# A change to a kernel

A Trainium2 kernel in raw Bass. Each change is traced through the code before it is run; then its result is given, and at the end why.

## The inputs

From the reference program:

~~~python
D_MODEL = 1024
BATCH = 1
SEQ = 1024
DEPTH = 4
DEC_BATCH = 8
DEC_SEQ = 1
PAST_LEN = 1024
PAGE_SIZE = 128
N_MIXERS = 3
N_RET = (DEPTH + 2) // 3
N_DIFF = (DEPTH + 1) // 3
N_LRU = DEPTH // 3
RET_HEADS = 4
RET_DK = 256
RET_DV = 512
RET_QK = RET_HEADS * RET_DK
RET_V = RET_HEADS * RET_DV
RET_CHUNK = 128
DIFF_HEADS = 8
DIFF_DK = 64
DIFF_DV = 2 * DIFF_DK
DIFF_QK = DIFF_HEADS * 2 * DIFF_DK
DIFF_V = DIFF_HEADS * DIFF_DV
Q_BLOCK = 128
LRU_WIDTH = 1536
LRU_BLOCKS = 12
LRU_BW = LRU_WIDTH // LRU_BLOCKS
CONV_W = 4
LRU_C = 8.0
NORM_EPS = 1e-6
kernel_name = 'hybrid_ret_diffattn_rglru_step'
~~~

The reference program's inputs, by name, type and shape:

~~~text
x_prompt: float32 [1, 1024, 1024]
x_sample: float32 [8, 1, 1024]
state_ret: float32 [2, 8, 4, 256, 512]
cache_k: float32 [1, 80, 128, 8, 128]
cache_v: float32 [1, 80, 128, 8, 128]
page_table: int32 [8, 8]
state_lru_h: float32 [1, 8, 1536]
state_lru_conv: float32 [1, 8, 3, 1536]
norm_g: float32 [4, 1024]
ret_w_in: float32 [2, 1024, 6144]
ret_w_out: float32 [2, 2048, 1024]
diff_w_in: float32 [1, 1024, 4096]
diff_q_gain: float32 [1, 64]
diff_k_gain: float32 [1, 64]
diff_lam_q1: float32 [1, 64]
diff_lam_k1: float32 [1, 64]
diff_lam_q2: float32 [1, 64]
diff_lam_k2: float32 [1, 64]
diff_sub_gain: float32 [1, 128]
diff_w_out: float32 [1, 1024, 1024]
lru_w_in: float32 [1, 1024, 3072]
lru_conv_w: float32 [1, 4, 1536]
lru_conv_b: float32 [1, 1536]
lru_wa: float32 [1, 12, 128, 128]
lru_ba: float32 [1, 1536]
lru_wx: float32 [1, 12, 128, 128]
lru_bx: float32 [1, 1536]
lru_lambda: float32 [1, 1536]
lru_w_out: float32 [1, 1536, 1024]
~~~

## The kernel

This version passes the check below. Parts that the changes do not touch are left out, as marked.

~~~python
from contextlib import ExitStack
import math
import numpy as np
import concourse.bass as bass
from concourse import mybir
P = 128
D_MODEL = 1024
SEQ = 1024
NS = 8
T = SEQ + NS
KT = D_MODEL // P
CHUNKS = [(0, 384), (384, 384), (768, 264)]
# ... lines 13 to 18 left out
RH, RDK, RDV = 4, 256, 512
# ... lines 20 to 27 left out
LRU_W, LRU_B = 1536, 12
LRU_IN, LRU_OUT = 24, 16
# ... lines 30 to 100 left out
UNIT_AT = [0, RET_UNITS, RET_UNITS + DIFF_IN + DIFF_OUT, RET_UNITS + DIFF_IN + DIFF_OUT + LRU_IN + LRU_OUT]
RAW_AT = UNIT_AT
FILL_AT = [0, 3, 5, 8]
# ... lines 104 to 107 left out
def trunk(nc, A, LAYERS=4):
    ctx = ExitStack()
    with ctx:
# ... lines 111 to 157 left out
        held = {x: sem(f"held_{x}") for x in ("sp", "pe", "dve")}
# ... lines 159 to 162 left out
        def load_w(sp, raw, j, src, kt=KT, held_wait=False):
# ... lines 164 to 168 left out
        def split_hi(act, unit, raw, j, kt=KT, q=None):
            act.wait_ge(w_loaded[j % 2], raw.half(j) * 16 + 16)
            act.wait_ge(unit_ps, ps_val(unit.at(j), 2) - 2 * NC_ if q is None else out_ps(unit, q))
# ... lines 172 to 176 left out
        def split_lo(pool, unit, j, kt=KT):
# ... lines 178 to 198 left out
        def unit_chunk(pe, unit, j, c, f, kt=KT, ks=None, new_h=False, q=None):
# ... lines 200 to 203 left out
            if ks[0] == 0:
                if c == 0:
                    pe.wait_ge(w_lo, w_val(unit, j, 0))
                pe.wait_ge(unit_ev, (ev_val(unit.at(j), c) if q is None else out_ev(unit, q)) - 2)
            out = (unit_bank(j, c) if q is None else bank[q % 2])[:, 0:w]
# ... lines 209 to 224 left out
        def half_of(f, part):
            if part is None or part in (0, 1):
                return range((part or 0) * FILL_K[f] // 2, FILL_K[f] if part is None else (part + 1) * FILL_K[f] // 2)
# ... lines 228 to 273 left out
        def norm_dve(dve, ch, layer, c, part=None, beside=None):
# ... lines 275 to 277 left out
            for k in half_of(f, part):
# ... lines 279 to 283 left out
                if beside is not None:
                    beside(k)
# ... lines 286 to 394 left out
        def input_dve(dve, ch):
# ... lines 396 to 405 left out
            for c in range(NC_):
                norm_dve(dve, ch, 0, c, beside=lambda k: add_pair(c + 1, k - 4) if k >= 4 and c + 1 < NC_ else None)
        def output_parts(layers):
            y_st = sem("y_st")
            q_end = UNIT_AT[layers - 1] + [RET_UNITS, DIFF_IN + DIFF_OUT, LRU_IN + LRU_OUT, RET_UNITS][layers - 1]
# ... lines 411 to 451 left out
        def rsqrt(dve, ch, x, scale, y, t, last_sem=None):
# ... lines 453 to 458 left out
            for n in range(3):
# ... lines 460 to 462 left out
                if n < 2 or last_sem is None:
# ... lines 464 to 544 left out
                    sp.wait_ge(r_g_st[i], 16 * 6 * (n - 1) + 16)
                sp.wait_ge(r_os_st, 16 * (n - 1) + 16)
                return
            for x in (r_o, r_su):
                sp.wait_ge(x, done(8 * n - 1))
            sp.wait_ge(r_so, done(2 * n - 1))
            sp.wait_ge(r_S_st, 16 * n + 16)
        def ret_end_wait(sp, lay):
            n = RH * (lay // 3 + 1)
            sp.wait_ge(r_fo, n + 1)
            for i in range(2):
                sp.wait_ge(r_on_st[i], 16 * 4 * n + 16)
                sp.wait_ge(r_g_st[i], 16 * 6 * n + 16)
            sp.wait_ge(r_os_st, 16 * n + 16)
            sp.wait_ge(r_S_st, 16 * n + 16)
            for i in range(4):
                sp.wait_ge(r_sst[i], 16 * 2 * n + 16)
            sp.wait_ge(r_te, RTR * n + 1)
        def out_sp(sp, lay, wout, U, R, fills, stage_wait, loaded=0, after=None, late_wait=None):
            st = stage_of(lay)
            for x, (f, k0) in enumerate(fills):
                kt = FILL_K[f]
                raw = Pos(R + 8 * x)
                if x == 0:
                    for j in range(2):
                        if j >= loaded:
                            load_w(sp, raw, j, w_block(wout, k0 * P, kt, j * P), kt)
                        if stage_wait is not None:
                            stage_wait(sp, lay, j)
                            stage_load(sp, st, f, k0, j)
                    if after is not None:
                        after(sp)
                for j in range(2 if x == 0 else 0, KT):
                    if j == 3:
                        sp.wait_ge(h_raw, fill_tiles(f, 0) + FILL_K[f])
                        stage_load(sp, st, f, k0, 2)
                    if j == 4 and x + 1 < len(fills):
                        sp.wait_ge(h_raw, fill_tiles(f, 1) + FILL_K[f])
                        if late_wait is not None:
                            late_wait(sp, lay)
                        stage_load(sp, st, *fills[x + 1], 0)
                        sp.wait_ge(h_raw, fill_tiles(f, 2) + FILL_K[f])
                        stage_load(sp, st, *fills[x + 1], 1)
                    load_w(sp, raw, j, w_block(wout, k0 * P, kt, j * P), kt)
        def stage_of(lay):
            al = arena()
            if lay == 2:
                al.at = LRU_STAGE
                return al.take(2, KT, WMAX)
            return al.take(2, 2, KT, WMAX)
        def out_square_buf(lay):
            al = arena()
            if lay != 2:
                al.take(2, 2, KT, WMAX)
            return al.take(2, WMAX)
        def out_pe(pe, lay, U, fills, last_layer):
            for x, (f, k0) in enumerate(fills):
                unit = Pos(U + 8 * x)
                final = x + 1 == len(fills) and not last_layer
                wave = final or x + 1 < len(fills)
                kt = FILL_K[f]
                for q, (j, c) in enumerate(out_order(wave)):
                    if final and (j, c) == (KT - 2, 1):
                        unit_chunk(pe, unit, j, c, f, kt, range(0, kt // 2), q=q)
                        norm_pe(pe, lay + 1, 0)
                        unit_chunk(pe, unit, j, c, f, kt, range(kt // 2, kt), q=q)
                    elif final and (j, c) == (KT - 1, 2):
                        unit_chunk(pe, unit, j, c, f, kt, range(0, kt // 4), q=q)
                        norm_pe(pe, lay + 1, 1)
                        unit_chunk(pe, unit, j, c, f, kt, range(kt // 4, kt), q=q)
                    else:
                        unit_chunk(pe, unit, j, c, f, kt, new_h=(j == 0), q=q)
                if final:
# ... lines 618 to 624 left out
        def out_act(act, lay, U, R, fills, last_layer, beside=None, begun=False):
            sqb = out_square_buf(lay)
            sqn = KT * NC_ * (lay + 1)
            for x, (f, k0) in enumerate(fills):
                unit, raw = Pos(U + 8 * x), Pos(R + 8 * x)
                more = x + 1 < len(fills)
                final = not more and not last_layer
                nf = fills[x + 1][0] if more else FILL_AT[lay + 1] if final else None
                if x == 0:
                    if not begun:
# ... lines 635 to 638 left out
                for q, (j, c) in enumerate(out_order(more or final)):
# ... lines 640 to 650 left out
                    if x == 0 and beside is not None and q in beside:
                        beside[q](act)
                    if nf is None:
# ... lines 654 to 680 left out
        def out_dve(dve, ch, lay, U, fills, last_layer, scale, beside=None, begun=False):
            st, sqb = stage_of(lay), out_square_buf(lay)
            sqn = KT * NC_ * (lay + 1)
            if not begun and lay not in (0, 3):
                clear_sums(dve, ch, lay)
            for x, (f, k0) in enumerate(fills):
                unit = Pos(U + 8 * x)
                more = x + 1 < len(fills)
                final = not more and not last_layer
                nf = fills[x + 1][0] if more else None
                if x == 0:
                    if not begun:
                        stage_dve(dve, st, f, 0, scale)
                        if lay in (0, 3):
                            clear_sums(dve, ch, lay)
                    stage_dve(dve, st, f, 1, scale, 0)
                for q, (j, c) in enumerate(out_order(more or final)):
                    residual_dve(dve, unit, q, j, c, final, sqb, sqn)
                    sqn += final
                    if q in FILL_BEHIND:
                        stage_dve(dve, st, f, FILL_BEHIND[q][0], scale, FILL_BEHIND[q][1])
                    if x == 0 and beside is not None and q in beside:
                        beside[q](dve, ch)
                    if more and (j, c) in ((KT - 1, 0), (KT - 1, 1)):
                        stage_dve(dve, st, nf, c, scale, 0)
                    if more and (j, c) == (KT - 2, 1):
                        stage_dve(dve, st, nf, 0, scale, 1)
                    if final and (j, c) in WAVE_TILES:
                        norm_dve(dve, ch, lay + 1, 0, WAVE_TILES[j, c])
                if final:
                    norm_dve(dve, ch, lay + 1, 1)
                    norm_dve(dve, ch, lay + 1, 2)
        def out_pool(pool, lay, U, fills, last_layer, beside=None):
            for x, (f, k0) in enumerate(fills):
                unit = Pos(U + 8 * x)
                for j in range(1 if x else 0, KT - 1):
                    split_lo(pool, unit, j + 1, FILL_K[f])
                    if x == 0 and beside is not None and j + 1 in beside:
                        beside[j + 1]()
                if x + 1 < len(fills) or not last_layer:
                    nf = fills[x + 1][0] if x + 1 < len(fills) else FILL_AT[lay + 1]
# ... lines 722 to 727 left out
        def ret_pe(pe, lay):
            f = FILL_AT[lay]
            def head(h, first):
                unit, raw, n1, n8, ntr = ret_places(lay, h)
                for s in range(36):
# ... lines 733 to 772 left out
                    if s in SREAD_AT:
                        g = SREAD_AT.index(s)
                        if g == 0:
                            pe.wait_ge(r_qz, done(n1.at(0)))
                            pe.wait_ge(r_fs, prior(n1.at(0)))
# ... lines 778 to 783 left out
                    if 0 <= t < NBLK:
                        if t == 0:
                            pe.wait_ge(unit_ev, ev_val(unit.at(7), 2))
                            pe.wait_ge(r_fo, prior(n1.at(0)))
# ... lines 788 to 792 left out
                    if t == 10:
# ... lines 794 to 796 left out
                        pe.wait_ge(r_fs, done(n1.at(0)))
# ... lines 798 to 804 left out
        def ret_act(act, lay):
            j_ = lay // 3
            def head(h, first):
                unit, raw, n1, n8, ntr = ret_places(lay, h)
                n2, n4, n6 = (Pos(x * RH * j_, h, x) for x in (2, 4, 6))
                for s in range(36):
# ... lines 811 to 816 left out
                    if j < 2:
                        if s == 0:
                            act.wait_ge(r_fo, prior(n1.at(0)))
# ... lines 820 to 825 left out
                    else:
                        t = s - 24
                        act.wait_ge(r_g_st[t % 2], n6.at(t // 2) * 16 + 16)
# ... lines 829 to 833 left out
                    for b in (range(4) if s == 12 else range(4, NS) if s == SREAD_AT[0] + 1 else []):
                        act.wait_ge(r_sst[b % 4], n2.at(b // 4) * 16 + 16)
                        act.wait_ge(r_so, prior(n2.at(0)) if b < 4 else done(n2.at(0)))
# ... lines 837 to 853 left out
                    for b in SUP_AT.get(s, ()):
                        act.wait_ge(r_hc, n1.at(0) * 16 + 16)
                        act.wait_ge(r_sld[b % 4], n2.at(b // 4) * 16 + 16)
# ... lines 857 to 868 left out
                    if s == SREAD_AT[1]:
                        act.wait_ge(r_so, done(n2.at(1)))
                        act.wait_ge(r_srs, prior(n1.at(0)))
                        act.activation(sjunk, RB[:, :], ACT.Square, accum_out=ssq).then_inc(r_ssq, 1)
                    if s == SREAD_AT[1] + 1:
                        act.wait_ge(r_srs, done(n1.at(0)))
                        act.wait_ge(r_fin, prior(n1.at(0)))
# ... lines 876 to 880 left out
                act.wait_ge(r_fo, done(n1.at(0)))
# ... lines 882 to 886 left out
        def ret_dve(dve, ch, lay):
            ch.link(nc.vector.memset(qz, 0.0))
            with dve.Fori(0, RH) as h:
                unit, raw, n1, n8, ntr = ret_places(lay, h)
                n2 = Pos(2 * RH * (lay // 3), h, 2)
                ch.loop(h, 0, RCH)
                for s in range(36):
                    if 1 <= s <= 18:
# ... lines 895 to 897 left out
                        if s == 1:
                            dve.wait_ge(r_hc, n1.at(0) * 16 + 16)
# ... lines 900 to 910 left out
                    if 0 <= t - 1 < NBLK:
                        r = t - 1
                        dve.wait_ge(r_st, done(n8.at(r)))
                        if r == 0:
                            dve.wait_ge(r_S_st, n1.at(0) * 16 + 16)
# ... lines 916 to 925 left out
                    if 0 <= t < NBLK:
                        dve.wait_ge(r_sc, done(n8.at(t)))
                        nc.vector.tensor_tensor(sdT[:, t % 2, :], SC[:, 0:P], decT, ALU.mult).then_inc(r_sd, 1)
                        if t == 0:
                            dve.wait_ge(unit_ev, ev_val(unit.at(7), 2))
                            dve.wait_ge(r_so, prior(n2.at(0)))
# ... lines 932 to 937 left out
                    for b in SUP_AT.get(s, ()):
                        dve.wait_ge(r_vld[b % 4], n2.at(b // 4) * 16 + 16)
# ... lines 940 to 945 left out
                    if s == SREAD_AT[1]:
                        dve.wait_ge(r_ssq, done(n1.at(0)))
                        dve.wait_ge(r_fs, prior(n1.at(0)))
                        rsqrt(dve, ch, ssq, 1.0 / RDV, s_r, nts, r_srs)
                    if t == 11:
                        dve.wait_ge(r_fin, done(n1.at(0)))
                        dve.wait_ge(r_os_st, n1.at(0) * 16 + 16)
# ... lines 953 to 1018 left out
        class Round:
            def __init__(self, i, proj, attn, dyn):
# ... lines 1021 to 1026 left out
                self.n1, self.n2, self.n3, self.n6, self.n9 = (pos(0, x) for x in (1, 2, 3, 6, 9))
# ... lines 1028 to 1030 left out
        def diff_rounds(eng, body, ch=None, then=None):
            body(Round(0, True, False, False))
            if then is not None:
                then()
            with eng.Fori(1, DH) as i:
                if ch is not None:
                    ch.loop(i, 1, DCH_PER)
                body(Round(i, True, True, True))
            if ch is not None:
# ... lines 1040 to 1126 left out
        def diff_pe(pe):
            def body(r):
# ... lines 1129 to 1145 left out
                def probs(tb, half):
                    if half == 0:
                        pe.wait_ge(d_pc, done(r.p8.at(tb)))
                    if tb == 2:
                        pe.wait_ge(d_ss, done(r.p1.at(0)))
                    if tb == 4 and half == 0:
                        pe.wait_ge(d_sv, done(r.p1.at(0)))
                    pe.wait_ge(d_pe, prior(r.p12.at(pidx(tb, half))))
                    for y in range(min(4, tb + 1 - 4 * half)):
                        b = 4 * half + y
                        last = nc.tensor.transpose(DTR[:, y * P:(y + 1) * P], S0[tb % 3][:, b * P:(b + 1) * P],
                                                   ident[:, :])
                    last.then_inc(d_pb, 1)
# ... lines 1159 to 1190 left out
                    nc.tensor.matmul(SWS, scw.to_broadcast([P, P]), se[:, SEQ:T], start=True, stop=True).then_inc(d_wp, 1)
                def value_row(b):
                    k = 8 + b
                    if b == 0:
                        pe.wait_ge(d_sv, done(r.p1.at(0)))
                        pe.wait_ge(d_mx, done(r.p16.at(14)))
                    pe.wait_ge(d_sl[k % 4], r.p4.at(k // 4) * 16 + 16)
                    for p in range(PAGES):
                        j = p % 4
                        last = nc.tensor.matmul(VAC[32 * j:32 * j + NS, :], wexp[:, p, b * NS:(b + 1) * NS],
                                                ring[:, k % 4, p * P:(p + 1) * P], start=(b == 0 and p < 4),
                                                stop=(b == NS - 1 and p >= 4))
                    last.then_inc(d_su, 1)
                def value_chunk(x):
                    c0 = CHUNKS[x][0]
                    if x == 2:
                        pe.wait_ge(unit_ev, ev_val(r.unit.at(-2), x))
                        pe.wait_ge(d_rg, prior(r.p9.at(8)))
                    else:
                        pe.wait_ge(unit_ev, ev_val(r.unit.at(2), x))
                        pe.wait_ge(d_rg, prior(r.n9.at(6)))
                    if r.attn and x == 1:
                        pe.wait_ge(d_mx, done(r.p16.at(15)))
                    if r.attn and x == 0:
                        pe.wait_ge(d_on, done(r.p8.at(7)))
                    for b, w in blocks_of(x):
                        if b < NBLK:
                            o = b * P - c0
                            last = nc.tensor.transpose(VTR[x][:, o:o + P], hraw[:, x % 2, o:o + w], ident[:, :])
                    last.then_inc(d_t1, 1)
                for s in range(12):
                    if (s >= 2 * NC_ if r.first else r.proj or s < NC_):
# ... lines 1223 to 1229 stand in the diff
                    if r.attn and 3 <= s <= 10:
                        if s == 3:
                            pe.wait_ge(d_rg, done(r.p9.at(8)))
                        values(s - 3)
                    for b in V_AT.get((s, 0), ()) if r.attn else ():
                        value_row(b)
                    if r.attn and s == 11:
                        pe.wait_ge(d_vo, done(r.p1.at(0)))
                        nc.tensor.matmul(OSB, vo, selv, start=True, stop=True).then_inc(d_vs, 1)
                    if r.attn and 6 <= s <= 9:
                        probs(s - 2, 1)
# ... lines 1241 to 1246 stand in the diff
                    if r.attn and s == 3:
                        self_keys()
                    for b in V_AT.get((s, 1), ()) if r.attn else ():
                        value_row(b)
                    if r.attn and s == 5:
                        sample_weights()
                    if r.first and s == 4:
                        pe.wait_ge(d_ld, 16 * 15)
                    if r.proj and 4 <= s <= 9:
                        x = s - 4
                        c0, w = CHUNKS[x % NC_]
                        pe.wait_ge(d_sqd, done(r.n6.at(x)))
                        pe.wait_ge(d_rg, prior(r.n9.at(x)))
                        if r.attn:
                            pe.wait_ge(d_on, done(r.p8.at(s - 3)))
                        nc.tensor.matmul(RG[:, 0:w], blk, ss[:, c0:c0 + w], start=True, stop=True).then_inc(d_sm, 1)
                    if r.proj and s >= 10:
                        value_chunk(s - 10)
                    if r.attn and s == 11:
                        pe.wait_ge(d_dn, done(r.p1.at(0)))
                        pe.wait_ge(d_pe, done(r.p12.at(11)))
                        for half in range(2):
                            for y in range(4):
                                last = nc.tensor.transpose(DB[half][:, y * P:(y + 1) * P], dall[:, 4 * half + y, :],
                                                           ident[:, :])
                            last.then_inc(d_D, 1)
                if r.attn:
                    pe.wait_ge(d_ssq, done(r.p1.at(0)))
                    nc.tensor.matmul(FSB, ones[:, :], osq2, start=True, stop=True).then_inc(d_F, 1)
            diff_rounds(pe, body)
            out_pe(pe, 1, UNIT_AT[1] + 32, [(4, 0)], LAST == 1)
        def diff_act(act):
# ... lines 1279 to 1282 left out
            def body(r):
                i = r.i
                def unit_evac(u):
# ... lines 1286 to 1292 left out
                    elif j < 3:
                        x = u - 3
                        act.wait_ge(d_sm, r.n6.at(x) + 1)
                        act.activation(ss[:, c0:c0 + w], src, ACT.Square).then_inc(d_sqd, 1)
                    else:
                        act.wait_ge(d_t1, prior(r.n3.at(0)) if c < 2 else done(r.n3.at(0)))
                        if c == 0:
                            act.wait_ge(unit_ev, ev_val(r.unit.at(1), 2))
                        if c == 2:
                            if r.attn:
                                act.wait_ge(d_sv, done(r.p1.at(0)))
                            act.wait_ge(d_vss, r.n1.at(0) * 16 + 16)
                            act.activation(vsf, unit_bank(j - 1, c)[:, 256:264], ACT.Copy)
                        act.activation(hraw[:, c % 2, 0:w], src, ACT.Copy).then_inc(unit_ev, 1)
                def value_evac(x):
                    c0 = CHUNKS[x][0]
                    nb = 3 if x < 2 else 2
                    act.wait_ge(d_t1, done(r.p3.at(x) if x == 2 else r.n3.at(x)))
                    if x == 0:
                        act.wait_ge(d_vst, r.n1.at(0) * 16 + 16)
                    act.activation(vf.rearrange("p b d -> p (b d)")[:, c0:c0 + nb * P], VTR[x][:, 0:nb * P], ACT.Copy)\
                       .then_inc(d_rg, 1)
                def probs_evac(tb, half):
                    act.wait_ge(d_pb, done(r.p12.at(pidx(tb, half))))
                    act.wait_ge(d_o, prior(r.p8.at(0)) if tb < 2 else done(r.p8.at(tb - 2)))
                    nb = min(4, tb + 1 - 4 * half)
                    act.activation(pT[tb % 2][:, 4 * half:4 * half + nb, :].rearrange("p b t -> p (b t)"),
                                   DTR[:, 0:nb * P], ACT.Copy).then_inc(d_pe, 1)
                def root_chunk(x):
                    c0, w = CHUNKS[x % NC_]
                    dst = (rq, rk)[x // NC_][:, c0:c0 + w]
                    act.wait_ge(d_sm, r.n6.at(x) + 4)
                    if x in (0, 3):
                        act.wait_ge(d_qk, prior(r.n1.at(0)))
                    act.activation(dst, RG[:, 0:w], ACT.Ln, bias=eps_t[:, 0:1], scale=1.0 / 64).then_inc(d_rg, 1)
                    act.wait_ge(d_rg, done(r.n9.at(x)))
                    act.activation(dst, dst, ACT.Exp, scale=-0.5).then_inc(d_rq, 1)
                for s in range(12):
                    if r.attn and s == 0:
                        value_evac(2)
                        act.preload_act_table_set("exp_and_others")
                    if r.attn and s == 1:
                        act.wait_ge(d_rg, done(r.p9.at(8)))
                        act.dma_start(A["v_rows_prompt"][0, 0, :, bass.ds(i - 1, 1), :]
                                      .rearrange("(b p) a d -> p b (a d)", p=P), vf).then_inc(d_vst, 16)
                        act.dma_start(A["v_cols_sample"][bass.ds(i - 1, 1), :, :].rearrange("a d b -> (a d) b"), vsf)\
                           .then_inc(d_vss, 16)
                    if (s > NC_ if r.first else r.proj or s <= NC_) and s >= 1:
                        unit_evac(s - 1)
                    if s == 4:
# ... lines 1343 to 1349 stand in the diff
                        act.wait_ge(d_o, done(r.p8.at(tb)))
                        if tb == 0:
                            act.wait_ge(d_dx, prior(r.p1.at(0)))
                        if tb % 4 == 0:
# ... lines 1354 to 1359 stand in the diff
                        act.activation(vo, VAC, ACT.Copy).then_inc(d_vo, 1)
                    if r.attn and s == 4:
                        act.wait_ge(d_ss, done(r.p1.at(0)))
                        act.activation(se, se, ACT.Exp, bias=snm, accum_out=sl).then_inc(d_sex, 1)
                    if r.attn and s == 11:
                        act.wait_ge(d_dx, done(r.p1.at(0)))
                        act.activation(drs, dx, ACT.Ln, bias=eps_t[:, 0:1], scale=1.0 / DV).then_inc(d_hr, 1)
                        act.wait_ge(d_hr, done(r.p2.at(0)))
                        act.activation(drs, drs, ACT.Exp, scale=-0.5).then_inc(d_hr, 1)
                    if s % NC_ == 0 and (s >= 2 * NC_ if r.first else r.proj or s == 0):
                        split_hi(act, r.unit, r.unit, s // NC_)
                    if r.last and s == 7:
                        split_hi(act, r.unit, r.unit, 1)
                    if r.attn and 6 <= s <= 9:
                        probs_evac(s - 2, 1)
                    if r.attn and 2 <= s <= 4:
                        c = s - 2
                        c0, w = CHUNKS[c]
                        act.wait_ge(unit_ev, ev_val(r.unit.at(-1), c))
                        act.dma_start(g_d[bass.ds(i - 1, 1), :, c0:c0 + w].rearrange("a p t -> (a p) t"),
                                      dgst[:, c % 2, 0:w]).then_inc(d_gst[c % 2], 16)
                    if r.attn and s < NBLK:
                        W = (s + 1) * P
                        act.wait_ge(d_nm, done(r.p8.at(s)))
                        for m in range(2):
                            x = (S0[s % 3], S1[s % 2])[m][:, 0:W]
                            act.activation(x, x, ACT.Exp, bias=nm2[:, s % 2, m:m + 1],
                                           accum_out=(l8[:, s:s + 1], l1[:, s % 2:s % 2 + 1])[m]).then_inc(d_ex, 1)
                    if r.proj and s == 11:
                        value_evac(0)
                if r.attn:
                    for half in range(2):
                        act.wait_ge(d_D, done(r.p2.at(half)))
# ... lines 1393 to 1408 left out
                if r.proj:
                    act.wait_ge(d_qk, done(r.n1.at(0)))
# ... lines 1411 to 1416 left out
            out_act(act, 1, UNIT_AT[1] + 32, RAW_AT[1] + 32, [(4, 0)], LAST == 1, beside={8: lru_setup_act})
        DCH_PER = 27
        def diff_dve(dve, ch):
# ... lines 1420 to 1454 left out
            def unit_part(r, u):
# ... lines 1456 to 1463 left out
                elif j < 3:
                    x = u - 3
                    dve.wait_ge(d_sqd, done(r.n6.at(x)))
# ... lines 1467 to 1471 left out
            def body(r):
                if r.attn:
                    ch.link(nc.vector.tensor_scalar(strip, strip, 0.5, None, ALU.mult))
                for s in range(12):
# ... lines 1476 to 1505 left out
                    if r.proj and s == 9:
                        dve.wait_ge(d_rq, done(r.n6.at(2)))
# ... lines 1508 to 1528 left out
                    if r.proj and s == 11:
                        dve.wait_ge(d_rq, done(r.n6.at(5)))
                        dve.wait_ge(d_kst, r.n1.at(0) * 16 + 16)
# ... lines 1532 to 1536 left out
            out_dve(dve, ch, 1, UNIT_AT[1] + 32, [(4, 0)], LAST == 1, 0.5, beside={8: lru_setup_dve})
        def diff_pool(pool):
# ... lines 1539 to 1544 left out
            out_pool(pool, 1, UNIT_AT[1] + 32, [(4, 0)], LAST == 1)
# ... lines 1546 to 1553 left out
        lpar = al.take(LRU_B, NPAR + 1)
        lout = al.take(LRU_B, NOUT)
# ... lines 1556 to 1558 left out
        sp_ = [al.take(LRU_B) for _ in range(6)]
# ... lines 1560 to 1566 left out
        l_pr, l_hst, l_ost = sem("l_pr"), sem("l_hst"), sem("l_ost")
        l_oev = sem("l_oev")
        CREDITS += [(x, 1) for x in (l_xc, l_tg, l_at, l_m, l_sq, l_h, l_th, l_pr)] + [(l_gt, 12)]
        CREDITS += [(x, 16) for x in (l_hst,)]
        LU, LF = UNIT_AT[2], FILL_AT[2]
        def lru_at(n):
            return (Pos(LU, n, 2), Pos(0, n, 1), Pos(0, n, 2), Pos(0, n, 3), Pos(0, n, 6))
        def store_states(sp, n):
            sp.wait_ge(l_pr, n + 2)
            sp.dma_start(on_d[bass.ds(n, 1), :, :].rearrange("a p t -> (a p) t"), pb).then_inc(l_hst, 16)
        def gates(sp, n, slot):
            for x, name in enumerate(("lru_wa", "lru_wx")):
                sp.dma_start(wax[:, slot, x, :], A[name][0, bass.ds(n, 1), :, :].rearrange("a c d -> (a c) d"))\
                  .then_inc(l_wl[slot], 16)
        def lru_setup_sp(sp):
            sp.dma_start(lpar.rearrange("p n c -> p (n c)"), A["lru_par"]).then_inc(l_ld, 16)
            gates(sp, 0, 0)
            gates(sp, 1, 1)
        def lru_sp(sp):
            win, wout = A["lru_w_in"][0], A["lru_w_out"][0]
            def weights(n):
                for j in range(2):
                    load_w(sp, Pos(LU, n, 2), j, w_block(win, 0, KT, n * P + j * LRU_W))
            weights(0)
            def block_pair(n, more):
                for x in range(2):
                    if more or x == 0:
                        weights(n + (x + 1))
                        store_states(sp, n + x)
                    if more:
                        gates(sp, n + (x + 2), x)
            with sp.Fori(0, LRU_B // 2 - 1) as i:
                block_pair(i * 2, True)
            block_pair(LRU_B - 2, False)
            sp.wait_ge(l_hst, 16 * (LRU_B - 2) + 16)
            for c in range(2):
                stage_load(sp, stage_of(2), 6, 0, c)
            out_sp(sp, 2, wout, LU + LRU_IN, LU + LRU_IN, [(6, 0), (7, KT)], None, late_wait=lru_stage_wait)
        def lru_stage_wait(sp, lay):
            store_states(sp, LRU_B - 1)
            sp.wait_ge(l_hst, 16 * LRU_B + 16)
            sp.wait_ge(l_ost, 16)
        def lru_pe(pe):
            def block(n, slot, pair, first=False):
                unit, n1, n2, n3, n6 = lru_at(n)
                for s in range(6):
                    if not (first and s < NC_):
                        unit_chunk(pe, unit, s // NC_, s % NC_, LF)
                    if s == 4:
                        pe.wait_ge(l_set, 1)
                        pe.wait_ge(l_xc, done(n1.at(0)))
                        pe.wait_ge(l_wl[slot], pair * 32 + 32)
                        pe.wait_ge(l_tg, prior(n6.at(0)))
                        for c in range(NC_):
                            c0, w = CHUNKS[c]
                            for x in range(2):
                                nc.tensor.matmul(bank[2 + 3 * x + c][:, 0:w], wax[:, slot, x, :], xcv[:, c0:c0 + w],
                                                 start=True, stop=True).then_inc(l_gt, 1)
            block(0, 0, 0, True)
            block(1, 1, 0)
            with pe.Fori(1, LRU_B // 2) as i:
                block(i * 2, 0, i)
                block(i * 2 + 1, 1, i)
            out_pe(pe, 2, LU + LRU_IN, [(6, 0), (7, KT)], LAST == 2)
        def lru_setup_act(act):
            act.wait_ge(l_z, 1)
            act.activation(sp_[1], sp_[1], ACT.Exp).then_inc(l_z, 1)
        def lru_act(act):
            def block(n, first=False, last=False):
                unit, n1, n2, n3, n6 = lru_at(n)
                def g_tanh(c):
                    c0, w = CHUNKS[c]
                    act.wait_ge(unit_ps, ps_val(unit.at(1), c))
                    act.wait_ge(l_pr, prior(n1.at(0)))
                    act.activation(lg[:, c0:c0 + w], unit_bank(1, c)[:, 0:w], ACT.Tanh, scale=0.5).then_inc(l_th, 1)
                if not first:
                    split_hi(act, unit, unit, 1)
                act.wait_ge(l_xc, prior(n1.at(0)))
# ... lines 1645 to 1649 left out
                        act.activation(xs8, unit_bank(0, c)[:, wp:w], ACT.Copy)
                    act.activation(xpad[:, 3 + c0:3 + c0 + wp], unit_bank(0, c)[:, 0:wp], ACT.Copy).then_inc(unit_ev, 1)
                split_hi(act, unit, unit, 2)
                g_tanh(0)
                g_tanh(1)
                if last:
                    g_tanh(2)
                    fill_high(act, FILL_AT[2] + 1, 0)
                    return
                gates_act(n, g_tanh)
                act.wait_ge(unit_ev, ev_val(unit.at(1), 2))
            def gates_act(n, g_tanh=None):
                unit, n1, n2, n3, n6 = lru_at(n)
                for c in range(NC_):
                    c0, w = CHUNKS[c]
                    for x in range(2):
                        act.wait_ge(l_gt, n6.at(2 * c + x) + 13)
                        act.activation((gtr, gti)[x][:, c0:c0 + w], bank[2 + 3 * x + c][:, 0:w], ACT.Tanh, scale=0.5,
                                       bias=lp[:, LBA + x:LBA + x + 1]).then_inc(l_tg, 1)
                act.wait_ge(l_tg, done(n6.at(5)))
                act.wait_ge(l_h, prior(n1.at(0)))
                act.activation(ga, gtr, ACT.Exp, scale=lp[:, LNY:LNY + 1], bias=lp[:, LNY:LNY + 1])
                act.activation(gtr, gtr, ACT.Tanh, scale=lp[:, LY:LY + 1], bias=lp[:, LY:LY + 1]).then_inc(l_at, 1)
                if g_tanh is not None:
                    g_tanh(2)
                act.wait_ge(l_m, done(n1.at(0)))
                act.activation(gm, gm, ACT.Sqrt, scale=0.25).then_inc(l_sq, 1)
            block(0, True)
            with act.Fori(1, LRU_B - 1) as n:
                block(n)
            block(LRU_B - 1, last=True)
            def tail(act):
                gates_act(LRU_B - 1)
# ... lines 1683 to 1689 stand in the diff
            lam, z, s, q, p, neg = sp_
            ch.link(nc.vector.tensor_copy(lam, lpar[:, :, LY]))
            ch.link(nc.vector.tensor_scalar(neg, lam, -1.0, None, ALU.mult))
            nc.vector.tensor_tensor(z, lam, neg, ALU.min).then_inc(l_z, 1)
            dve.wait_ge(l_z, 2)
            ch.link(nc.vector.tensor_scalar(s, z, 2.0, None, ALU.add))
            ch.link(nc.vector.reciprocal(s, s))
            ch.link(nc.vector.tensor_tensor(s, s, z, ALU.mult))
            ch.link(nc.vector.tensor_tensor(q, s, s, ALU.mult))
            ch.link(nc.vector.tensor_scalar(p, q, 1.0 / 19, None, ALU.mult))
            for k in range(17, 2, -2):
                ch.link(nc.vector.scalar_tensor_tensor(p, p, 1.0 / k, q, ALU.add, ALU.mult))
            ch.link(nc.vector.scalar_tensor_tensor(p, p, 1.0, s, ALU.add, ALU.mult))
            ch.link(nc.vector.tensor_scalar(neg, neg, 0.0, 0.5, ALU.max, ALU.mult))
            ch.link(nc.vector.tensor_tensor(p, p, neg, ALU.add))
            nc.vector.tensor_scalar(lpar[:, :, LY], p, 8.0, None, ALU.mult)
            nc.vector.tensor_scalar(lpar[:, :, LNY], p, -8.0, None, ALU.mult)
            ch.link(nc.vector.tensor_scalar(lpar[:, :, LBA:LBX + 1], lpar[:, :, LBA:LBX + 1], 0.5, None, ALU.mult))
            dve.sem_inc(l_set, 1)
        def lru_dve(dve, ch):
            ch.link(nc.vector.memset(xpad[:, 0:3], 0.0))
            def block(n, last=False):
                unit, n1, n2, n3, n6 = lru_at(n)
                ch.link(nc.vector.tensor_copy(lp, lpar[:, bass.ds(n, 1), :].rearrange("p a c -> p (a c)")))
                dve.wait_ge(unit_ev, ev_val(unit.at(0), 2))
                dve.wait_ge(l_gt, n6.at(0) + 12)
                cs = lp[:, LC0:LC0 + 24].rearrange("p (b r) -> p b r", r=3)
                oc = lo[:, OCS:OCS + 24].rearrange("p (b r) -> p b r", r=3)
                nc.vector.tensor_copy(lo[:, OC:OC + 3], xpad[:, SEQ:SEQ + 3])
                nc.vector.tensor_copy(oc[:, :, 0:2], cs[:, :, 1:3])
                nc.vector.tensor_copy(oc[:, :, 2], xs8)
                for k in range(4):
                    tap = lp[:, LW + k:LW + k + 1]
                    src_s = cs[:, :, k] if k < 3 else xs8
                    if k == 0:
                        nc.vector.tensor_scalar(xcv[:, SEQ:T], src_s, tap, lp[:, LB:LB + 1], ALU.mult, ALU.add)
                        ins = nc.vector.tensor_scalar(xcv[:, 0:SEQ], xpad[:, 0:SEQ], tap, lp[:, LB:LB + 1], ALU.mult,
                                                      ALU.add)
                    else:
                        nc.vector.scalar_tensor_tensor(xcv[:, SEQ:T], src_s, tap, xcv[:, SEQ:T], ALU.mult, ALU.add)
                        ins = nc.vector.scalar_tensor_tensor(xcv[:, 0:SEQ], xpad[:, k:k + SEQ], tap, xcv[:, 0:SEQ],
                                                             ALU.mult, ALU.add)
                    if k < 3:
                        ch.link(ins)
                ins.then_inc(l_xc, 1)
                def g_mul(c):
                    c0, w = CHUNKS[c]
                    dve.wait_ge(l_th, done(n3.at(c)))
                    dve.wait_ge(unit_ev, ev_val(unit.at(1), c) - 1)
                    nc.vector.scalar_tensor_tensor(lg[:, c0:c0 + w], lg[:, c0:c0 + w], 1.0,
                                                   unit_bank(1, c)[:, 0:w], ALU.add, ALU.mult).then_inc(unit_ev, 1)
                g_mul(0)
                g_mul(1)
                if last:
                    stage_dve(dve, stage_of(2), FILL_AT[2] + 1, 0, 0.5, 0)
                    g_mul(2)
                    stage_dve(dve, stage_of(2), FILL_AT[2] + 1, 0, 0.5, 1)
                    return
                states(n, g_mul)
            def states(n, g_mul=None):
                unit, n1, n2, n3, n6 = lru_at(n)
                dve.wait_ge(l_at, done(n1.at(0)))
# ... lines 1752 to 1759 stand in the diff
                ch.link(nc.vector.tensor_tensor(gti, gti, gm, ALU.mult))
# ... lines 1761 to 1766 stand in the diff
                ch.link(nc.vector.tensor_copy(lout[:, bass.ds(n, 1), :].rearrange("p a c -> p (a c)"), lo))
            with dve.Fori(0, LRU_B - 1) as n:
                ch.loop(n, 0, LCH_PER)
                block(n)
            ch.done(LRU_B - 1)
            clear_sums(dve, ch, 2)
# ... lines 1773 to 1780 stand in the diff
                    split_lo(pool, Pos(LU, n, 2), j + 1)
                product(n)
            def product(n):
                pool.wait_ge(l_h, done(n))
                pool.wait_ge(l_hst, n * 16 + 16)
                pool.tensor_tensor(pb, hb, lg, ALU.mult).then_inc(l_pr, 1)
            block(0, (1,))
            with pool.Fori(1, LRU_B - 1) as n:
                block(n, (0, 1))
            for j in range(2):
                split_lo(pool, Pos(LU, LRU_B - 1, 2), j + 1)
            out_pool(pool, 2, LU + LRU_IN, [(6, 0), (7, KT)], LAST == 2, beside={3: lambda: product(LRU_B - 1)})
        block = ctx.enter_context(nc.Block())
        LAST = LAYERS - 1
        output_sp = output_parts(LAYERS)
        ret_fills = {lay: [(FILL_AT[lay] + 1, 0), (FILL_AT[lay] + 2, KT)] for lay in (0, 3)}
        @block.sync
        def _(sp):
            for x, n in CREDITS:
                sp.sem_inc(x, n)
            sp.sem_inc(unit_ps, CR_PS)
            sp.sem_inc(unit_ev, CR)
            sp.sem_inc(ss_done, KT * NC_)
            input_sp(sp)
            ret_sp(sp, 0)
            if LAYERS > 1:
                diff_sp(sp)
            if LAYERS > 2:
                lru_sp(sp)
            if LAYERS > 3:
                ret_sp(sp, 3)
            output_sp(sp)
        @block.tensor
        def _(pe):
            pe.wait_ge(const_ms, 2)
            input_pe(pe)
            for lay in range(LAYERS):
                if lay in (0, 3):
                    ret_pe(pe, lay)
                    out_pe(pe, lay, UNIT_AT[lay] + 48, ret_fills[lay], LAST == lay)
# ... lines 1821 to 1823 left out
        def _(act):
            act.wait_ge(const_ms, 2)
            input_act(act)
            for lay in range(LAYERS):
                if lay in (0, 3):
                    ret_act(act, lay)
                    out_act(act, lay, UNIT_AT[lay] + 48, RAW_AT[lay] + 48, ret_fills[lay], LAST == lay)
# ... lines 1831 to 1833 left out
        def _(dve):
            ch = Chain(dve, dve_own)
            input_dve(dve, ch)
            for lay in range(LAYERS):
                if lay in (0, 3):
                    ret_dve(dve, ch, lay)
                    out_dve(dve, ch, lay, UNIT_AT[lay] + 48, ret_fills[lay], LAST == lay, 1.0)
# ... lines 1841 to 1843 left out
        def _(pool):
            split_lo(pool, Pos(0), 0)
            split_lo(pool, Pos(0), 1)
            for lay in range(LAYERS):
                if lay in (0, 3):
                    ret_pool(pool, lay)
                    out_pool(pool, lay, UNIT_AT[lay] + 48, ret_fills[lay], LAST == lay)
                else:
                    (diff_pool, lru_pool)[lay - 1](pool)
_OUTS = (("y_cols", (D_MODEL, T)),
         ("ret_state_prompt", (2, 1, RH, RDK, RDV)), ("ret_state_sample", (2, NS, RH, RDK, RDV)),
         ("k_cols", (DH, DV, T)), ("v_rows_prompt", (1, 1, SEQ, DH, DV)), ("v_cols_sample", (DH, DV, NS)),
         ("lru_cols", (P, LRU_B * 36)))
def kernel(**inputs):
# ... lines 1858 to 1870 left out
    laid["lru_par"] = _np.transpose(_np.concatenate(rows, axis=0).reshape(-1, LRU_B, P), (2, 1, 0)).reshape(P, -1)
# ... lines 1872 to 1891 left out
    lru = _np.transpose(_np.asarray(out["lru_cols"]).reshape(P, LRU_B, 36), (2, 1, 0)).reshape(36, LRU_W)
# ... lines 1893 to 1899 left out
~~~

## The check

Each version is built for the chip and then run in the instruction-level simulator with its race detector on. The run must end, and the outputs must be finite and agree with the reference within bounds. A version can fail by a data race, a semaphore race, a deadlock, NaN or inf, wrong values, a read of memory that it has not written, or a refusal by the build. The simulator fills memory that was never written with NaN and refuses most reads of bytes that still belong to an earlier tile.

## Change 1, to the kernel above

~~~diff
--- before.py
+++ after.py
@@ -1223,7 +1223,7 @@
                         unit_chunk(pe, r.unit, s // NC_ - 1, s % NC_, FILL_AT[1], ks=range(0, KT // 2))
                     if r.attn and s < NBLK and s != 4:
                         scores(s)
-                    if r.attn and 2 <= s <= 9:
+                    if r.attn and 2 <= s <= 9 and s != 4:
                         probs(s - 2, 0)
                     if r.attn and s == 0:
                         value_chunk(2)
@@ -1241,6 +1241,7 @@
                     if (s >= 2 * NC_ if r.first else r.proj or s < NC_):
                         unit_chunk(pe, r.unit, s // NC_ - 1, s % NC_, FILL_AT[1], ks=range(KT // 2, KT))
                     if r.attn and s == 4:
+                        probs(s - 2, 0)
                         scores(s)
                     if r.attn and s in K_AT:
                         key_rows(K_AT[s])
@@ -1343,7 +1344,7 @@
                         act.preload_act_table_set("natural_log_exp_and_others")
                     if r.proj and 5 <= s <= 10:
                         root_chunk(s - 5)
-                    if r.attn and 2 <= s <= 9:
+                    if r.attn and 2 <= s <= 9 and s != 4:
                         probs_evac(s - 2, 0)
                     if r.attn and 3 <= s <= 10:
                         tb = s - 3
@@ -1354,6 +1355,8 @@
                             act.wait_ge(d_ost[tb // 4], r.p1.at(0) * 16 + 16)
                         act.activation(junk, DOB[:, 0:P], ACT.Square, accum_out=dsq[:, tb:tb + 1])
                         act.activation(dall[:, tb, :], DOB[:, 0:P], ACT.Copy).then_inc(d_on, 1)
+                    if r.attn and s == 4:
+                        probs_evac(s - 2, 0)
                     if r.attn and s == 11:
                         act.wait_ge(d_su, r.p16.at(15) + 5)
                         act.wait_ge(d_vs, prior(r.p1.at(0)))
@@ -1683,7 +1686,7 @@
             def states(act):
                 act.wait_ge(l_oev, 1)
                 act.dma_start(A["lru_cols"], lout.rearrange("p n c -> p (n c)")).then_inc(l_ost, 16)
-            out_act(act, 2, LU + LRU_IN, LU + LRU_IN, [(6, 0), (7, KT)], LAST == 2, beside={5: tail, 8: states}, begun=True)
+            out_act(act, 2, LU + LRU_IN, LU + LRU_IN, [(6, 0), (7, KT)], LAST == 2, beside={5: tail, 12: states}, begun=True)
         LCH_PER = 9
         def lru_setup_dve(dve, ch):
             dve.wait_ge(l_ld, 16)
@@ -1752,8 +1755,13 @@
                 ch.link(nc.vector.tensor_tensor(gm, ga, ga, ALU.mult))
                 nc.vector.scalar_tensor_tensor(gm, gm, 1.0, gtr, ALU.add, ALU.mult).then_inc(l_m, 1)
                 ch.link(nc.vector.scalar_tensor_tensor(gti, gti, 1.0, xcv, ALU.add, ALU.mult))
-                if g_mul is not None:
-                    g_mul(2)
+                if g_mul is None:
+                    return
+                g_mul(2)
+                scan(n)
+                last_states(n)
+            def scan(n):
+                unit, n1, n2, n3, n6 = lru_at(n)
                 dve.wait_ge(l_sq, done(n1.at(0)))
                 dve.wait_ge(l_pr, prior(n1.at(0)))
                 nc.vector.tensor_tensor(tmp_s, ga[:, SEQ:T], lp[:, LH0:LH0 + NS], ALU.mult)
@@ -1761,6 +1769,8 @@
                 nc.vector.tensor_tensor(hb[:, SEQ:T], tmp_s, gti[:, SEQ:T], ALU.add)
                 nc.vector.tensor_tensor_scan(hb[:, 0:SEQ], ga[:, 0:SEQ], gti[:, 0:SEQ], 0.0, ALU.mult, ALU.add)\
                   .then_inc(l_h, 1)
+            def last_states(n):
+                unit, n1, n2, n3, n6 = lru_at(n)
                 dve.wait_ge(l_h, done(n1.at(0)))
                 nc.vector.tensor_copy(lo[:, OHS:OHS + NS], hb[:, SEQ:T])
                 ch.link(nc.vector.tensor_copy(lo[:, OH:OH + 1], hb[:, SEQ - 1:SEQ]))
@@ -1773,8 +1783,12 @@
             block(LRU_B - 1, last=True)
             def tail(dve, ch):
                 states(LRU_B - 1)
+            def tail_scan(dve, ch):
+                scan(LRU_B - 1)
+            def tail_states(dve, ch):
+                last_states(LRU_B - 1)
                 dve.sem_inc(l_oev, 1)
-            out_dve(dve, ch, 2, LU + LRU_IN, [(6, 0), (7, KT)], LAST == 2, 0.5, beside={5: tail}, begun=True)
+            out_dve(dve, ch, 2, LU + LRU_IN, [(6, 0), (7, KT)], LAST == 2, 0.5, beside={6: tail, 8: tail_scan, 10: tail_states}, begun=True)
         def lru_pool(pool):
             def block(n, js):
                 for j in js:
~~~

### Trace

1. Hunks in order.
   - PE, first half of slot s: `probs(s - 2, 0)` is skipped at s == 4 (S0[2], DTR, `d_pc`, `d_ss`, `d_pe`, `d_pb`).
   - PE, second half of slot 4: `probs(2, 0)` is added before `scores(4)`.
   - ACT, slot 4: `probs_evac(2, 0)` moves behind the DOB evacuation for tb = 1 (pT[0], dall, dsq, `d_on`, `d_pe`).
   - ACT, layer 2 output: `states` moves from trip q = 8 to q = 12 (`l_oev`, `l_ost`, lout).
   - DVE: `states` now stops after the gti product when `g_mul` is None. `scan` and `last_states` become separate functions (`l_sq`, `l_h`, hb, lo, lout).
   - DVE, layer 2 output: `beside` goes from {5: tail} to {6: tail, 8: tail_scan, 10: tail_states}; `l_oev` moves to q = 10.

2. PE at s = 4. The old order was first half of the unit chunk, probs(2,0), values(1), second half, scores(4). The new one is first half, values(1), second half, probs(2,0), scores(4). Does the `d_pb` numbering change? probs(1,0) is at s = 3, probs(3,0) at s = 5, and the half-1 calls start at s = 6, so `pidx` order is kept. S0[2] is next filled from scores(5), which PE issues at s = 5, still behind probs(2,0). The Trainium skill's TensorE page has matmuls start and complete in program order. That question closes.

3. ACT at s = 4. It now waits `d_o` for tb = 1 first, then `d_pb` for (2,0). Can that be a cycle? values(1) precedes probs(2,0) on PE and consumes pT[1], evacuated by ACT at s = 3. The write of pT[0] waits `act.wait_ge(d_o, ... done(r.p8.at(tb - 2)))`, meaning values(0), already met. PE's RG matmul at s = 4 waits `d_on` for p8.at(1), which ACT now gives earlier. No cycle appears. The bodies of `values` and `scores` are left out, but their relative order is unchanged.

4. DVE split for block n < 11. `states(n, g_mul)` runs the products, `g_mul(2)`, `scan(n)` and `last_states(n)` in the former order. The link count per trip is unchanged, so `LCH_PER = 9` still fits. Closed.

5. DVE tail for block 11. At q = 6 it waits `l_at`, computes gm, increments `l_m`, and finishes the first gti product. At q = 8 it waits `l_sq`, then scans into hb. At q = 10 it waits `l_h` for its own scan, copies to lo and lout, and does `dve.sem_inc(l_oev, 1)`. Does anything between trips overwrite ga, gti or gm? The residual and stage code is partly left out; stage buffers come from `stage_of(2)` at LRU_STAGE. The first fill's stage chunks share this space, but `stage_load` of the second fill sits behind `late_wait`. That wait must be traced.

6. ACT `tail` at q = 5 waits `l_m`, now produced at DVE q = 6. DVE reaches it after the residual of q = 6, which needs PE chunk 6, tile j = 2. Tile 2 must have been split by ACT before trip 5 ends. Lines 640 to 650, where the splits stand, are left out. Tile 2 needs tile 0 finished, so a split by trip 5 suffices, and these lines come before `beside[q](act)`. Likely fine.

7. Pool. `split_lo` for tiles 1, 2, 3, then `beside[3]` runs product(11), waiting `l_h` from DVE q = 8. Chunks 6 to 8 use tile 2, so they need nothing behind product(11). Then `pool.tensor_tensor(pb, hb, lg, ALU.mult).then_inc(l_pr, 1)` brings `l_pr` to 1 credit + 12 = 13. Closed.

8. SP in layer 2's `out_sp`, fills [(6,0),(7,KT)], x = 0. At j == 4, `x + 1 < len(fills)` holds, so `late_wait(sp, lay)` runs before `load_w(sp, raw, 4, ...)`. `lru_stage_wait` does `store_states(sp, 11)`: `l_pr` >= 13, met after product(11). Then `l_hst` >= 208, met by twelve stores plus a credit of 16. Then `sp.wait_ge(l_ost, 16)`. The printed CREDITS lines give `l_hst` 16 and `l_ost` nothing. The only increment of `l_ost` is the DMA in ACT's `states`, now at q = 12. So tile 4 of the output weights is not loaded until ACT reaches trip 12.

9. Can ACT reach trip 12 without tile 4? Three column chunks per tile give j = 0 and 1 together: q 0 to 5, 2: 6 to 8, 3: 9 to 11, 4: 12 to 14. An interleave of `out_order(True)` appears for tiles 6 and 7: `stage_dve` for (KT-1, 0), part 0, must precede (KT-2, 1), part 1. PE chunk 12 has c == 0 and waits `w_lo` for tile 4, so ACT's `split_hi` of tile 4 has to be done before PE can run chunk 12. `split_hi` opens with `act.wait_ge(w_loaded[j % 2], raw.half(j) * 16 + 16)`, the load of tile 4.

10. Where does that split stand? Its exact trip is in the omitted lines. Pool's loop gives the scheme: during tile j it does `split_lo(pool, unit, j + 1, ...)`. The matching ACT split of tile 4 belongs to tile 3, trips 9 to 11. At the old q = 8, `states` stood ahead of trips 9 to 11, so its `l_ost` DMA was issued before ACT asked for tile 4. At q = 12 it stands behind them.

11. Cycle by hand: ACT at 9 to 11 waits `w_loaded[0]` for tile 4; SP has that load behind `l_ost` >= 16; `l_ost` is raised by ACT's DMA at trip 12, behind the waiting split. The Trainium skill's PSUM page calls ScalarE's queue strict FIFO, so ACT does not pass the wait. DVE finishes tile 3's chunks and `l_oev` becomes 1 at q = 10, without helping: the DMA itself is never issued. Pool then stalls on tile 4's low half and PE on chunk 12. An escape exists only if the omitted code splits tile 4 inside trip 12 after `beside`, which would make each tile's split late for its own first chunk.

12. Weighing. The attention reordering and the DVE split close. The later `states` on ACT against `late_wait` on SP closes a wait cycle on every schedule, given a split one tile ahead. No earlier wrong access was found. The forecast is a hang in layer 2's output projection; the remaining doubt is the unseen place of the split.

Verdict before the run: it deadlocks (chance of passing: 17 in 100).

### Result

The version deadlocked.

~~~text
DeadlockException: Deadlock detected!
simulate(): machine quiescent with 7 timeline(s) still parked — deadlock:
  Core 0: ACT waits for SP, SP waits for ACT.
  The program has branches, so an instruction said to be still to come may never run.
  Core 0: ACT is stuck at I-16416 (EventSemaphore, just before kernel.py:174): w_loaded0 (Sem100) is 1056 and must be >= 1072. SP I-1408 (DMACopy, kernel.py:167) would add 16, but comes 8 instructions after I-1398, where SP is stuck; 25 more instructions would add to it.
  Core 0: SP is stuck at I-1398 (DMACopy, kernel.py:299): l_ost (Sem239) is 0 and must be >= 16. ACT I-16424 (DMACopy, kernel.py:1688) would add 16, but comes 6 instructions after I-16416, where ACT is stuck.
  Core 0: PE is stuck at I-9115 (EventSemaphore, just before kernel.py:216): w_lo (Sem104) is 264 and must be >= 265. PL I-22385 (TensorTensor, kernel.py:181) would add 1, but PL is stuck at it; 103 more instructions would add to it.
  Core 0: PL is stuck at I-22385 (TensorTensor, kernel.py:181): w_hi (Sem103) is 264 and must be >= 265. ACT I-16417 (Activation, kernel.py:174) would add 1, but comes 1 instruction after I-16416, where ACT is stuck; 103 more instructions would add to it.
  Core 0: DVE is stuck at I-20473 (EventSemaphore, just before kernel.py:330): unit_ps (Sem105) is 399 and must be >= 400. PE I-9140 (Matmult, kernel.py:218) would add 1, but comes 24 instructions after I-9115, where PE is stuck; 155 more instructions would add to it.
~~~

## Trying a fix

Steps 8 to 11 found it: ACT I-16416 needs w_loaded0 1072 but reads 1056; SP I-1398 needs l_ost 16 but reads 0, and ACT I-16424 is behind the wait. The key 12 is the fault; key 8 restores ACT's order and keeps the DVE split.

~~~diff
--- before.py
+++ after.py
@@ -1687,5 +1687,5 @@
                 act.wait_ge(l_oev, 1)
                 act.dma_start(A["lru_cols"], lout.rearrange("p n c -> p (n c)")).then_inc(l_ost, 16)
-            out_act(act, 2, LU + LRU_IN, LU + LRU_IN, [(6, 0), (7, KT)], LAST == 2, beside={5: tail, 12: states}, begun=True)
+            out_act(act, 2, LU + LRU_IN, LU + LRU_IN, [(6, 0), (7, KT)], LAST == 2, beside={5: tail, 8: states}, begun=True)
         LCH_PER = 9
         def lru_setup_dve(dve, ch):
~~~

ACT issues the `l_ost` DMA before asking for tile 4, so SP can load it. The new risk is that ACT at q = 8 now waits for `l_oev` from DVE's q = 10, which needs chunks 9 and 10 of tile 3. Their high half is likely split by trip 6, ahead of `states`; Pool splits the low half before `product`. A later split would hang. The attention part raised no message before this hang. Chance of passing: 86 in 100.

The patched version passed the check.

The pass confirms that `states` at q = 8 breaks the cycle, and that ACT can wait there for DVE's q = 10: tile 3's high half, which the forecast placed by a guess at left-out lines, is split before that. The patch cures the fault and gives up the later place of `states`. Taking the `l_ost` wait later on SP is another place. The patched version was not run on a chip.

## Why change 1 failed

Neither stream can pass its own wait, so the DMA that raises a semaphore may not stand behind a wait for a load that another engine issues only after waiting on that semaphore for this DMA's increment. The rule comes from the code and the message. Before the change, `states` at q = 8 came ahead of tile 4's split. A chip would hang too, since each engine runs its own instruction stream and waits on semaphores.

The trace in hindsight. The forecast of a hang was right, by the real cause. Steps 8 and 11 decided it: `late_wait` ahead of tile 4's load, and `states` behind tile 4's split. The recount agrees with `l_hst` 12 * 16 + 16 = 208, `l_pr` 1 + 12 = 13, and chunk 12 as tile 4's first.

Steps 6, 9 and 10 rested on left-out lines for the trips of the splits and for `out_order`. The result settles that tile 4's split comes before `states` at q = 12, which closes the escape in step 11; its exact trip stays unprinted. DVE was waiting for the chunk that PE could not start, so it had passed its q = 10 work, as step 11 said.

The trace named no second fault, and the pass of the patched version showed none: the attention reordering and the DVE split are still in it.

To carry over. When a store that raises a semaphore moves later in one engine's loop, find every wait on that semaphore and check which loads stand behind it, and whether the storing engine needs one of them before its new place.
